# A change to a kernel

A Trainium2 kernel in Tile for eight cores. Each change is traced through the code before it is run; then its result is given, and at the end why.

## The reference

~~~python
import jax, jax.numpy as jnp
from jax import lax
import numpy as np
D_MODEL = 1024
BATCH = 1
SEQ = 1024
DEPTH = 1
HEAD_DIM = 64
FOX_HEADS = 8
DIL_GROUPS = ((128, 1), (512, 4), (2048, 16))
DIL_HEADS_PER_GROUP = 4
DIL_HEADS = DIL_HEADS_PER_GROUP * len(DIL_GROUPS)
D_FF = 4 * D_MODEL
ROPE_THETA = 500000.0
ROPE_DIM = HEAD_DIM // 4
Q_BLOCK = 128
EPS = 1e-6
NEG_INF = -1e30
FOX_W = FOX_HEADS * HEAD_DIM
DIL_W = DIL_HEADS * HEAD_DIM
DIL_OUT_W = DIL_HEADS_PER_GROUP * HEAD_DIM
IN_SPLIT_SIZES = (FOX_W, FOX_W, FOX_W, FOX_HEADS, DIL_W, DIL_W, DIL_W, D_MODEL, D_MODEL)
D_IN = sum(IN_SPLIT_SIZES)
kernel_name = 'hybrid_fox_dilated_gated_block'
def _rms_norm(x, g):
    xf = x.astype(jnp.float32)
    y = xf * lax.rsqrt(jnp.mean(xf * xf, axis=-1, keepdims=True) + EPS)
    return (y * g.astype(jnp.float32)).astype(x.dtype)
def _partial_rope(x, positions):
    half = ROPE_DIM // 2
    inv_freq = jnp.power(jnp.float32(ROPE_THETA), -jnp.arange(half, dtype=jnp.float32) * 2.0 / ROPE_DIM)
    ang = positions.astype(jnp.float32)[:, None] * inv_freq[None, :]
    cos = jnp.cos(ang)[None, :, None, :]
    sin = jnp.sin(ang)[None, :, None, :]
    xf = x.astype(jnp.float32)
    x1 = xf[..., :half]
    x2 = xf[..., half:ROPE_DIM]
    out = jnp.concatenate([x1 * cos - x2 * sin, x2 * cos + x1 * sin, xf[..., ROPE_DIM:]], axis=-1)
    return out.astype(x.dtype)
def _fox_attention(q, k, v, log_f):
    B, S, H, D = q.shape
    nb = S // Q_BLOCK
    scale = D ** -0.5
    F = jnp.cumsum(log_f, axis=1)
    F_k = jnp.transpose(F, (0, 2, 1))[:, :, None, :]
    k_pos = jnp.arange(S)
    q_blocks = jnp.swapaxes(q.reshape(B, nb, Q_BLOCK, H, D), 0, 1)
    F_blocks = jnp.swapaxes(F.reshape(B, nb, Q_BLOCK, H), 0, 1)
    def one_block(args):
        q_blk, F_blk, i = args
        s = jnp.einsum('bqhd,bkhd->bhqk', q_blk, k, preferred_element_type=jnp.float32) * scale
        s = s + jnp.transpose(F_blk, (0, 2, 1))[..., None] - F_k
        q_pos = i * Q_BLOCK + jnp.arange(Q_BLOCK)
        mask = k_pos[None, :] <= q_pos[:, None]
        s = jnp.where(mask[None, None], s, NEG_INF)
        p = jax.nn.softmax(s, axis=-1)
        return jnp.einsum('bhqk,bkhd->bqhd', p.astype(v.dtype), v)
    out = lax.map(one_block, (q_blocks, F_blocks, jnp.arange(nb)))
    return jnp.swapaxes(out, 0, 1).reshape(B, S, H, D)
def _dilated_group(q, k, v, window, dilation):
    B, S, H, D = q.shape
    L = S // dilation
    W = window // dilation
    blk = W
    Lp = -(-L // blk) * blk
    nb = Lp // blk
    N = B * dilation
    scale = D ** -0.5
    def to_sub(t):
        t = jnp.transpose(t.reshape(B, L, dilation, H, D), (0, 2, 1, 3, 4)).reshape(N, L, H, D)
        t = jnp.pad(t, ((0, 0), (0, Lp - L), (0, 0), (0, 0)))
        return t.reshape(N, nb, blk, H, D)
    def with_prev(t):
        prev = jnp.pad(t[:, :-1], ((0, 0), (1, 0), (0, 0), (0, 0), (0, 0)))
        return jnp.concatenate([prev, t], axis=2)
    qs = to_sub(q)
    k2 = with_prev(to_sub(k))
    v2 = with_prev(to_sub(v))
    s = jnp.einsum('nbqhd,nbkhd->nbhqk', qs, k2, preferred_element_type=jnp.float32) * scale
    a = jnp.arange(blk)
    kk = jnp.arange(2 * blk)
    bidx = jnp.arange(nb)
    diff = blk + a[:, None] - kk[None, :]
    key_idx = bidx[:, None] * blk - blk + kk[None, :]
    mask = ((diff >= 0) & (diff <= W))[None, :, :] & (key_idx >= 0)[:, None, :]
    s = jnp.where(mask[None, :, None], s, NEG_INF)
    m = jnp.max(s, axis=-1, keepdims=True)
    p = jnp.exp(s - m)
    denom = jnp.sum(p, axis=-1, keepdims=True)
    lse = (m + jnp.log(denom))[..., 0]
    out = jnp.einsum('nbhqk,nbkhd->nbqhd', (p / denom).astype(v.dtype), v2)
    out = out.reshape(N, Lp, H, D)[:, :L]
    out = jnp.transpose(out.reshape(B, dilation, L, H, D), (0, 2, 1, 3, 4)).reshape(B, S, H, D)
    lse = jnp.transpose(lse, (0, 1, 3, 2)).reshape(N, Lp, H)[:, :L]
    lse = jnp.transpose(lse.reshape(B, dilation, L, H), (0, 2, 1, 3)).reshape(B, S, H)
    return out, lse
def _dilated_mixture(q, k, v):
    outs, lses = [], []
    for g, (window, dilation) in enumerate(DIL_GROUPS):
        sl = slice(g * DIL_HEADS_PER_GROUP, (g + 1) * DIL_HEADS_PER_GROUP)
        o, lse = _dilated_group(q[:, :, sl], k[:, :, sl], v[:, :, sl], window, dilation)
        outs.append(o)
        lses.append(lse)
    outs = jnp.stack(outs, axis=0)
    alpha = jax.nn.softmax(jnp.stack(lses, axis=0), axis=0)
    return jnp.sum(alpha[..., None].astype(outs.dtype) * outs, axis=0)
def setup_float32(seed: int = 0) -> dict:
    key = jax.random.key(0)
    ks = jax.random.split(key, 12)
    f32 = jnp.float32
    def nrm(k, shape, fan_in):
        return jax.random.normal(k, shape, f32) * (fan_in ** -0.5)
    return {
        'x': jax.random.normal(ks[0], (BATCH, SEQ, D_MODEL), f32),
        'norm_attn_g': 1.0 + 0.02 * jax.random.normal(ks[1], (DEPTH, D_MODEL), f32),
        'w_in': nrm(ks[2], (DEPTH, D_MODEL, D_IN), D_MODEL),
        'b_forget': 2.0 + 0.5 * jax.random.normal(ks[3], (DEPTH, FOX_HEADS), f32),
        'w_branch_a': nrm(ks[4], (DEPTH, FOX_W, D_MODEL), FOX_W),
        'w_branch_b': nrm(ks[5], (DEPTH, DIL_OUT_W, D_MODEL), DIL_OUT_W),
        'w_out': nrm(ks[6], (DEPTH, D_MODEL, D_MODEL), D_MODEL),
        'norm_mlp_g': 1.0 + 0.02 * jax.random.normal(ks[7], (DEPTH, D_MODEL), f32),
        'w_up': nrm(ks[8], (DEPTH, D_MODEL, D_FF), D_MODEL),
        'w_down': nrm(ks[9], (DEPTH, D_FF, D_MODEL), D_FF),
        'norm_final_g': 1.0 + 0.02 * jax.random.normal(ks[10], (D_MODEL,), f32),
    }
def reference_float32(x, norm_attn_g, w_in, b_forget, w_branch_a, w_branch_b, w_out,
              norm_mlp_g, w_up, w_down, norm_final_g):
    B, S, _ = x.shape
    positions = jnp.arange(S)
    split_points = [int(v) for v in np.cumsum(IN_SPLIT_SIZES)[:-1]]
    for l in range(DEPTH):
        h = _rms_norm(x, norm_attn_g[l])
        proj = h @ w_in[l]
        qa, ka, va, fa, qb, kb, vb, ga, gb = jnp.split(proj, split_points, axis=-1)
        log_f = jax.nn.log_sigmoid(fa.astype(jnp.float32) + b_forget[l].astype(jnp.float32))
        oa = _fox_attention(qa.reshape(B, S, FOX_HEADS, HEAD_DIM),
                            ka.reshape(B, S, FOX_HEADS, HEAD_DIM),
                            va.reshape(B, S, FOX_HEADS, HEAD_DIM), log_f)
        qb = _partial_rope(qb.reshape(B, S, DIL_HEADS, HEAD_DIM), positions)
        kb = _partial_rope(kb.reshape(B, S, DIL_HEADS, HEAD_DIM), positions)
        ob = _dilated_mixture(qb, kb, vb.reshape(B, S, DIL_HEADS, HEAD_DIM))
        ya = oa.reshape(B, S, FOX_W) @ w_branch_a[l]
        yb = ob.reshape(B, S, DIL_OUT_W) @ w_branch_b[l]
        mixed = jax.nn.sigmoid(ga) * ya + jax.nn.sigmoid(gb) * yb
        x = x + mixed @ w_out[l]
        h = _rms_norm(x, norm_mlp_g[l])
        x = x + jnp.square(jax.nn.relu(h @ w_up[l])) @ w_down[l]
    return _rms_norm(x, norm_final_g)
_drawn_inputs = setup_float32
def setup_float32(seed=0):
    import zlib
    import numpy as np
    out = dict(_drawn_inputs(seed))
    spreads = {}
    factors = {'norm_attn_g': 6.822, 'norm_mlp_g': 8.932, 'norm_final_g': 8.483}
    for name, (base, spread) in spreads.items():
        noise = np.random.default_rng([zlib.crc32(name.encode()), seed]).standard_normal(out[name].shape)
        drawn = base * np.exp(spread * noise) if base else spread * noise
        out[name] = __import__('jax').numpy.asarray(drawn.astype(out[name].dtype))
    for name, factor in factors.items():
        out[name] = (out[name] * factor).astype(out[name].dtype)
    return out
def setup_inputs():
    return {k: jnp.asarray(v).astype(jnp.bfloat16) for k, v in setup_float32(0).items()}
def reference(**inputs):
    out = reference_float32(**{k: v.astype(jnp.float32) for k, v in inputs.items()})
    return jax.tree.map(lambda v: v.astype(jnp.bfloat16), out)
~~~

## The kernel

This version passes the check below. Parts that the changes do not touch are left out, as marked.

~~~python
import numpy as np
import concourse.bass as bass
from concourse import mybir
F32 = mybir.dt.float32
BF16 = mybir.dt.bfloat16
F16 = mybir.dt.float16
ACT = mybir.ActivationFunctionType
ALU = mybir.AluOpType
AX = mybir.AxisListType
NEG = -1.0e30
EPS = 1e-6
NW = 15
GROUPS = [list(range(8))]
def input_shard_spec():
    return {}
def _np_bf16():
    import ml_dtypes
    return ml_dtypes.bfloat16
def _tables():
    i = np.arange(128)
    tau = np.where(i < 64, 2 * i, 2 * (i - 64) + 1)
    m = np.arange(128)
    out = {}
    out["ident"] = np.eye(128)
    ok = tau[None, :] <= tau[:, None]
    out["fS"] = np.where(ok, 0, NEG)
    out["fT"] = np.where(ok.T, 0, NEG)
    d = m[:, None] - m[None, :]
    g2 = [np.where((d % 8 == 0) & (d + 128 * j >= 0), 0, NEG) for j in (3, 2, 1, 0)]
    g1 = [np.where((d % 2 == 0) & (d + 128 * j >= 0) & (d + 128 * j <= 256), 0, NEG) for j in (0, 1, 2)]
    MS, MT = [], []
    for p in range(2):
        g0 = {}
        for e in (-1, 0, 1):
            diff = (2 * m + p)[:, None] - (128 * e + tau)[None, :]
            g0[e] = np.where((diff >= 0) & (diff <= 128), 0, NEG)
        blocks = g2 + [g0[0], g0[1], g1[0], g1[1], g0[-1], g1[2]]
        MS.append(np.concatenate(blocks, 1))
        MT.append(np.concatenate([b.T for b in blocks], 1))
    out["MS"] = np.stack(MS)
    out["MT"] = np.stack(MT)
    inv = np.power(np.float32(500000.0), -np.arange(8, dtype=np.float32) * 2.0 / 16)
    def cs(t):
        a = (t.astype(np.float32)[..., None] * inv).astype(np.float32)
        c, s_ = np.cos(a), np.sin(a)
        return np.concatenate([c, c, s_, s_], -1).astype(np.float32)
    ropeA = cs(128 * np.arange(8)[None, :] + tau[:, None]).reshape(128, 256)
    ropeB = np.stack([cs(2 * (128 * np.arange(4)[None, :] + m[:, None]) + p).reshape(128, 128) for p in range(2)])
    tri = (tau[:, None] <= tau[None, :]).astype(np.float32)
    return out, np.concatenate([tri, np.ones((128, 128), np.float32), ropeA], 1), ropeB
def kernel(tc, ins, outs):
    nc = tc.nc
    x = ins["x"]
    w_in = ins["w_in"][0].rearrange("(k p) c -> p k c", p=128)
    wa_d = ins["w_branch_a"][0].rearrange("(k p) c -> p k c", p=128)
    wb_d = ins["w_branch_b"][0].rearrange("(k p) c -> p k c", p=128)
    wo_d = ins["w_out"][0].rearrange("(k p) c -> p k c", p=128)
    wu_d = ins["w_up"][0].rearrange("(k p) c -> p k c", p=128)
    wd_d = ins["w_down"][0].rearrange("(k p) c -> p k c", p=128)
    out = outs[0]
    bf = _np_bf16()
    tabs, tri_np, ropeB_np = _tables()
    inl = {k: nc.inline_tensor(np.ascontiguousarray(v.astype(bf)), name="tb_" + k) for k, v in tabs.items()}
    qk_np = np.zeros((64, 5632), np.float16)
    qk_np[1:4, 0:1024] = 64.0
    qk_np[0, 2048:4096] = 64.0
    inl_qk = nc.inline_tensor(qk_np, name="tb_qk")
    inl_tri = nc.inline_tensor(np.ascontiguousarray(tri_np.astype(np.float32)), name="tb_tri")
    inl_rb = nc.inline_tensor(np.ascontiguousarray(ropeB_np), name="tb_ropeb")
    from contextlib import ExitStack
    st = ExitStack()
    with st:
        cst = st.enter_context(tc.sbuf_pool(name="cst", bufs=1))
        wk = st.enter_context(tc.sbuf_pool(name="wk", bufs=1))
        w8 = st.enter_context(tc.sbuf_pool(name="w8", bufs=NW))
        ps = st.enter_context(tc.psum_pool(name="ps", bufs=2))
        BUFS = {"s": 3, "t": 2, "v": 1, "m": 1, "g": 1}
        def P(tag, name, shape=(128, 512), dt=F32):
            return ps.tile(list(shape), dt, name=name, tag=tag, bufs=BUFS[tag])
        def slot(name, shape, dt=BF16):
            return w8.tile(list(shape), dt, name=name, tag="w")
        ld = nc.sync.dma_start
        st.enter_context(tc.manual_schedule())
        chain = []
        def after(ins, name):
            tc.add_manual_dep(ins.ins, name, mybir.DependencyInfo(mybir.DependencyClass.Sync, mybir.DependencyReason.DATA),
                              reason="pace")
        def bulk(out_, in_, gate=None):
            n = out_.shape[1] // 2
            for h in range(2):
                d = ld(out=out_[:, h * n:(h + 1) * n, :], in_=in_[:, h * n:(h + 1) * n, :])
                if len(chain) >= 2:
                    after(d, chain[-2].ins.name)
                if gate is not None:
                    after(d, gate.ins.name)
                chain.append(d)
        xt = []
        def load_x(R, n=1):
            xv = x[0, R * 128:(R + n) * 128, :].rearrange("(r i w) d -> w i r d", w=2, i=64)
            for w in range(2):
                (nc.scalar.dma_start if w and R == 0 else ld)(out=xs_[R // 4][w * 64:(w + 1) * 64, R % 4:R % 4 + n, :], in_=xv[w])
            for q in range(R, R + n):
                xt.append(xs_[q // 4][:, q % 4, :])
        nc.scalar.preload_act_table_set("natural_log_exp_and_others")
        wz = wk.tile([128, 512], BF16, name="wz")
        nc.vector.memset(wz[:], 0.0)
        for i in range(8):
            pz = P("t", "pz")
            nc.tensor.matmul(pz[:], wz[:, 0:128], wz[:], start=True, stop=True)
        xs_ = [slot("xA", [128, 4, 1024]), slot("xB", [128, 4, 1024])]
        load_x(0)
        ident = cst.tile([128, 128], BF16, name="ident")
        ld(out=ident[:], in_=inl["ident"][:, :])
        g1v = cst.tile([128, 8], BF16, name="g1v")
        ld(out=g1v[:], in_=ins["norm_attn_g"][0].rearrange("(k p) -> p k", p=128))
        load_x(1)
        load_x(2, 2)
        pid = nc.sync.partition_id()
        par = pid % 2
        hj = pid // 2
        f64 = pid * 64
        j64 = hj * 64
        QB, KB, VB = 1544, 2312, 3080
        GA = 3848
        WA = slot("WA", [128, 8, 336])
        WB = slot("WB", [128, 8, 448])
        def lw(t, c, off, n=64):
            ld(out=t[:, :, c:c + n], in_=w_in[:, :, bass.ds(off, n)], allow_slow_non_contiguous=True)
        lw(WA, 0, j64 + VB)
        lw(WA, 64, f64 + 1024)
        lw(WA, 128, j64 + KB)
        lw(WA, 192, pid + 1536, 1)
        bfor = cst.tile([128, 1], BF16, name="bfor")
        ld(out=bfor[:], in_=ins["b_forget"][0:1, bass.ds(pid, 1)].to_broadcast([128, 1]))
        load_x(4, 2)
        load_x(6, 2)
        lw(WA, 208, f64)
        lw(WA, 272, f64 + 512)
        hTa = slot("hTa", [128, 4, 1024], F16)
        hTb = slot("hTb", [128, 4, 1024], F16)
        hown = slot("hown", [128, 8, 512], F16)
        def hk(k):
            return (hTa if k < 4 else hTb)[:, k % 4, :]
        idh = cst.tile([128, 128], F16, name="idh")
        nhalf = cst.tile([128, 1], F32, name="nhalf")
        epsv = cst.tile([128, 1], F32, name="epsv")
        nc.vector.memset(nhalf[:], -0.5)
        nc.vector.memset(epsv[:], EPS)
        nc.vector.tensor_copy(idh[:], ident[:])
        QK = cst.tile([128, 5632], F16, name="QK")
        qf, kf, k0 = QK[:, 0:1024], QK[:, 1024:2048], QK[:, 2048:3072]
        k1, k2 = QK[:, 3072:3584], QK[:, 3584:4096]
        qD = QK[:, 4096:5632].rearrange("p (g c) -> p g c", g=3)
        aA = cst.tile([128, 8, 216], F16, name="aA")
        aB = cst.tile([128, 4, 450], F16, name="aB")
        F4 = cst.tile([128, 8, 4], F16, name="F4")
        xrA = wk.tile([128, 8, 65], F32, name="xrA")
        xrB = wk.tile([128, 4, 5, 16], F32, name="xrB")
        zf = wk.tile([128, 8], F32, name="zf")
        one8 = wk.tile([128, 8], F32, name="one8")
        G = nc.gpsimd
        def memsets():
            G.memset(aA[:].rearrange("p r (a c) -> p r a c", a=3)[:, :, 0:2, 64:65], 1.0)
            G.memset(aB[:, :, 384:385], 1.0)
            G.memset(aB[:, :, 449:450], 1.0)
            G.memset(F4[:, :, 0:1], 64.0)
            G.memset(one8[:], 1.0)
        wd = []
        def load_wd(i, gate=None):
            n_, c = i // 4, i % 4
            t = slot("wd%d" % i, [128, 8, 512])
            bulk(t[:], wd_d[:, c * 8:(c + 1) * 8, n_ * 512:(n_ + 1) * 512], gate)
            wd.append(t)
        dgs = {}
        def stats(R):
            ss = wk.tile([128, 1], F32, name="ss", tag="ss", bufs=4)
            junk = wk.tile([128, 1024], BF16, name="junk", tag="junk", bufs=2)
            nc.scalar.activation(junk[:], xt[R], ACT.Square, accum_out=ss[:])
            rr = wk.tile([128, 1], F32, name="rs", tag="rs", bufs=4)
            if R < 2:
                nc.scalar.activation(rr[:], ss[:], ACT.Ln, bias=epsv[:], scale=1.0 / 1024)
                nc.scalar.activation(rr[:], rr[:], ACT.Exp, scale=-0.5)
            else:
                G.tensor_scalar(ss[:], ss[:], 1.0 / 1024, EPS, ALU.mult, ALU.add)
                G.tensor_tensor(rr[:], ss[:], nhalf[:], ALU.pow)
            dgs[R] = rr
        def diag(R):
            dg = wk.tile([128, 128], F16, name="dg", tag="dg", bufs=4)
            nc.vector.tensor_scalar(dg[:], ident[:], dgs[R][:], None, ALU.mult)
            dgs[R] = dg
        def flip(R):
            t, dg = xt[R], dgs[R]
            pa, pb = P("s", "pxa", (128, 4, 128)), P("s", "pxb", (128, 4, 128))
            for k in range(8):
                nc.tensor.matmul((pa if k < 4 else pb)[:, k % 4, :], t[:, k * 128:(k + 1) * 128], dg[:], start=True, stop=True)
            cols = slice(R * 128, (R + 1) * 128)
            nc.vector.tensor_tensor(hTa[:, :, cols], pa[:], g1v[:, 0:4].unsqueeze(2).to_broadcast([128, 4, 128]), ALU.mult)
            nc.vector.tensor_tensor(hTb[:, :, cols], pb[:], g1v[:, 4:8].unsqueeze(2).to_broadcast([128, 4, 128]), ALU.mult)
        def owncopy(R):
            G.tensor_copy(hown[:, 0:4, R * 64:(R + 1) * 64], hTa[:, :, bass.ds(pv * 64 + R * 128, 64)])
            G.tensor_copy(hown[:, 4:8, R * 64:(R + 1) * 64], hTb[:, :, bass.ds(pv * 64 + R * 128, 64)])
        def projA(R):
            pA = P("t", "pA")
            for k in range(8):
                nc.tensor.matmul(pA[:, 0:193], hk(k)[:, R * 128:(R + 1) * 128], WA[:, k, 0:193], start=(k == 0), stop=(k == 7))
            nc.scalar.copy(aA[:, R, :].rearrange("p (a c) -> p a c", a=3)[:, :, 0:64], pA[:, 0:192].rearrange("p (a c) -> p a c", a=3))
            nc.scalar.copy(xrA[:, R, :], pA[:, 128:193])
        def projQK(h):
            pq = P("s", "pq")
            for k in range(8):
                nc.tensor.matmul(pq[:], WA[:, k, 208:336], hk(k)[:, h * 512:(h + 1) * 512], start=(k == 0), stop=(k == 7))
            nc.scalar.mul(qf[0:64, h * 512:(h + 1) * 512], pq[0:64, :], 0.125)
            nc.vector.tensor_copy(kf[0:64, h * 512:(h + 1) * 512], pq[64:128, :])
        for i, o_ in enumerate((QB, QB + 256, QB + 512, KB + 256, KB + 512, VB + 256, VB + 512)):
            lw(WB, i * 64, j64 + o_)
        pv = nc.gpsimd.partition_id() % 2
        ld(out=QK[64:128, :], in_=inl_qk[:, :])
        rB = cst.tile([128, 4, 32], F32, name="rB")
        ld(out=rB[:].rearrange("p a b -> p (a b)"), in_=inl_rb[bass.ds(par, 1), :, :].rearrange("o p c -> (o p) c"))
        tri = cst.tile([128, 512], F32, name="tri")
        ld(out=tri[:], in_=inl_tri[:, :])
        def rope(xr, cos, sin, o1, o2, shp, nm, lo, hi):
            A_ = wk.tile(shp, F32, name="rpA" + nm)
            B_ = wk.tile(shp, F32, name="rpB" + nm)
            G.tensor_tensor(A_[:], xr, cos, ALU.mult)
            G.tensor_tensor(B_[:], xr, sin, ALU.mult)
            G.tensor_tensor(o1, lo(A_), hi(B_), ALU.subtract)
            G.tensor_tensor(o2, hi(A_), lo(B_), ALU.add)
        def projB(b):
            pB = [None]
            def part(k0_, k1_):
                if k0_ == 0:
                    pB[0] = P("s", "pB")
                for k in range(k0_, k1_):
                    nc.tensor.matmul(pB[0][:, 0:448], hown[:, k, b * 128:(b + 1) * 128], WB[:, k, :], start=(k == 0), stop=(k == 7))
                if k1_ == 8:
                    nc.scalar.copy(aB[:, b, 0:384], pB[0][:, 0:384])
                    nc.scalar.copy(aB[:, b, 385:449], pB[0][:, 384:448])
                    nc.scalar.copy(xrB[:, b], pB[0][:, 0:320].rearrange("p (h d) -> p h d", d=64)[:, :, 0:16])
                    qk = aB[:, b, 0:320].rearrange("p (h d) -> p h d", d=64)
                    rope(xrB[:, b], rB[:, b, 0:16].unsqueeze(1).to_broadcast([128, 5, 16]),
                         rB[:, b, 16:32].unsqueeze(1).to_broadcast([128, 5, 16]),
                         qk[:, :, 0:8], qk[:, :, 8:16], [128, 5, 16], "b", lambda t: t[:, :, 0:8], lambda t: t[:, :, 8:16])
            return [lambda: part(0, 4), lambda: part(4, 8)]
        fillB = [projB(b) for b in range(4)]
        for R in range(4):
            stats(R)
            if R == 1:
                memsets()
        diag(0)
        diag(1)
        flip(0)
        diag(2)
        flip(1)
        for R in range(7):
            if R + 3 < 8:
                diag(R + 3)
            if R + 2 < 8:
                flip(R + 2)
            projA(R)
            if R + 4 < 8:
                stats(R + 4)
            owncopy(R)
            if R == 5:
                projQK(0)
        owncopy(7)
        fS = cst.tile([128, 128], BF16, name="fS")
        fT = cst.tile([128, 128], BF16, name="fT")
        ld(out=fS[:], in_=inl["fS"][:, :])
        ld(out=fT[:], in_=inl["fT"][:, :])
        MS = cst.tile([128, 1280], BF16, name="MS")
        MT = cst.tile([128, 1280], BF16, name="MT")
        ld(out=MS[:], in_=inl["MS"][bass.ds(par, 1), :, :].rearrange("o p c -> (o p) c"))
        ld(out=MT[:], in_=inl["MT"][bass.ds(par, 1), :, :].rearrange("o p c -> (o p) c"))
        wgb = slot("wgb", [128, 4096])
        wg = wgb[:, 0:2048].rearrange("p (k c) -> p k c", c=256)
        wb = wgb[:, 2048:4096].rearrange("p (k c) -> p k c", c=1024)
        for i in range(2):
            ld(out=wg[:, :, i * 128:(i + 1) * 128], in_=w_in[:, :, bass.ds(pid * 128 + (GA + i * 1024), 128)])
        xo = cst.tile([128, 1024], BF16, name="xo")
        xv = x[0, bass.ds(pid * 128, 128), :].rearrange("(i w) d -> w i d", w=2)
        for w in range(2):
            ld(out=xo[w * 64:(w + 1) * 64, :], in_=xv[w])
        wa = slot("wa", [128, 4, 1024])
        bulk(wa[:], wa_d)
        bulk(wb, wb_d)
        wo = []
        for n_ in range(2):
            t = slot("wo%d" % n_, [128, 8, 512])
            bulk(t[:], wo_d[:, :, n_ * 512:(n_ + 1) * 512])
            wo.append(t)
        g2v = cst.tile([128, 8], BF16, name="g2v")
        ld(out=g2v[:], in_=ins["norm_mlp_g"][0].rearrange("(k p) -> p k", p=128))
        gfv = cst.tile([128, 1024], BF16, name="gfv")
        ld(out=gfv[:], in_=ins["norm_final_g"][:].unsqueeze(0).to_broadcast([128, 1024]))
        wu = []
        def load_wu(c, gate=None):
            t = slot("wu%d" % c, [128, 8, 512])
            bulk(t[:], wu_d[:, :, c * 512:(c + 1) * 512], gate)
            wu.append(t)
        for c in range(4):
            load_wu(c)
        projA(7)
        rA = tri[:, 256:512].rearrange("p (r c) -> p r c", c=32)
        rope(xrA[:, :, 0:16], rA[:, :, 0:16], rA[:, :, 16:32], aA[:, :, 144:152], aA[:, :, 152:160], [128, 8, 16], "a",
             lambda t: t[:, :, 0:8], lambda t: t[:, :, 8:16])
        az = wk.tile([128, 8], F32, name="az")
        nc.vector.tensor_scalar(zf[:].unsqueeze(2), xrA[:, :, 64:65], bfor[:], None, ALU.add)
        nc.vector.tensor_scalar(az[:], zf[:], -1.0, None, ALU.mult)
        nc.vector.tensor_tensor(az[:], az[:], zf[:], ALU.min)
        nc.scalar.activation(az[:], az[:], ACT.Exp)
        nc.scalar.activation(az[:], az[:], ACT.Ln, bias=1.0)
        nc.scalar.preload_act_table_set("exp_and_others")
        lf = wk.tile([128, 8], F32, name="lf")
        nc.vector.scalar_tensor_tensor(lf[:], zf[:], 0.0, az[:], ALU.min, ALU.subtract)
        cs = wk.tile([128, 8], F32, name="cs")
        nc.vector.tensor_tensor_scan(cs[:], one8[:], lf[:], 0.0, ALU.mult, ALU.add)
        nc.vector.tensor_tensor(cs[:], cs[:], lf[:], ALU.subtract)
        projQK(1)
        load_wu(4)
        load_wu(5)
        pF = P("m", "pF")
        nc.tensor.matmul(pF[:, 0:8], tri[:, 0:128], lf[:], start=True, stop=False)
        nc.tensor.matmul(pF[:, 0:8], tri[:, 128:256], cs[:], start=False, stop=True)
        nF = wk.tile([128, 8], F32, name="nF")
        nc.vector.tensor_scalar(nF[:], pF[:, 0:8], -1.0 / 64, None, ALU.mult)
        for i in range(3):
            nc.vector.tensor_copy(F4[:, :, 1 + i], nF[:])
            if i < 2:
                nc.vector.tensor_tensor(nF[:], nF[:], F4[:, :, 1 + i], ALU.subtract)
        for f in fillB[0]:
            f()
        fill = fillB[1] + fillB[2] + fillB[3]
        gS = cst.tile([128, 8, 256], F16, name="gS")
        def gates(a, h):
            pg = [None]
            def part(k0_, k1_):
                if k0_ == 0:
                    pg[0] = P("s" if a == 0 else "g", "pg")
                for k in range(k0_, k1_):
                    nc.tensor.matmul(pg[0][:], wg[:, k, a * 128:(a + 1) * 128], hk(k)[:, h * 512:(h + 1) * 512], start=(k == 0), stop=(k == 7))
                if k1_ == 8:
                    nc.scalar.activation(gS[:, h * 4:h * 4 + 4, a * 128:(a + 1) * 128], pg[0][:].rearrange("p (s t) -> p s t", s=4), ACT.Tanh, scale=0.5)
            return [lambda: part(0, 4), lambda: part(4, 8)]
        for a in range(2):
            for h in range(2):
                fill += gates(a, h)
        def run_fill(n):
            for _ in range(min(n, len(fill))):
                fill.pop(0)()
        for h in range(2):
            pr = P("t", "pr")
            for b in range(4):
                nc.tensor.matmul(pr[64:68, b * 128:(b + 1) * 128], F4[:, h * 4 + b, :], idh[:], start=True, stop=True)
            (nc.scalar.copy if h else nc.vector.tensor_copy)(kf[64:68, h * 512:(h + 1) * 512], pr[64:68, :])
        def trK0():
            pt0 = P("v", "pt0", (128, 1024), F16)
            for R in range(8):
                nc.tensor.transpose(pt0[0:64, R * 128:(R + 1) * 128], aA[:, R, 144:208], idh[:])
            nc.scalar.copy(k0[0:64, :], pt0[0:64, :])
        def trB1():
            pt1 = P("v", "pt1", (128, 1024), F16)
            pt3 = P("m", "pt3", (128, 1024), F16)
            for b in range(4):
                nc.tensor.transpose(pt1[:, b * 128:(b + 1) * 128], aB[:, b, 0:128], idh[:])
                nc.tensor.transpose(pt3[:, b * 128:(b + 1) * 128], aB[:, b, 128:256], idh[:])
            nc.scalar.mul(qD[0:64, 0, :], pt1[0:64, 0:512], 0.125)
            nc.scalar.mul(qD[0:64, 1, :], pt1[64:128, 0:512], 0.125)
            nc.vector.tensor_scalar(qD[0:64, 2, :], pt3[0:64, 0:512], 0.125, None, ALU.mult)
            nc.vector.tensor_copy(k1[0:64, :], pt3[64:128, 0:512])
        def trB2():
            pt2 = P("v", "pt2", (128, 1024), F16)
            for b in range(4):
                nc.tensor.transpose(pt2[0:64, b * 128:(b + 1) * 128], aB[:, b, 256:320], idh[:])
            nc.vector.tensor_copy(k2[0:64, :], pt2[0:64, 0:512])
        po_cur = {}
        oF = cst.tile([64, 1024], BF16, name="oF")
        oD = cst.tile([64, 512], BF16, name="oD")
        def put_mrow(mx, q_ap, ncol):
            negm = wk.tile([128, 1], F16, name="negm", tag="negm", bufs=4)
            if ncol == 1:
                nc.vector.tensor_scalar(negm[:], mx[:, 0:1], -1.0 / 64, None, ALU.mult)
            elif ncol == 2:
                nc.vector.tensor_scalar(negm[:], mx[:, 0:1], mx[:, 1:2], -1.0 / 64, ALU.max, ALU.mult)
            else:
                nc.vector.tensor_scalar(mx[:, 0:1], mx[:, 0:1], mx[:, 1:2], None, ALU.max)
                nc.vector.tensor_scalar(negm[:], mx[:, 0:1], mx[:, 2:3], -1.0 / 64, ALU.max, ALU.mult)
            return negm
        class Fox:
            def __init__(self, b):
                self.b = b
            def s(self):
                b = self.b
                n = 128 * (b + 1)
                mx = wk.tile([128, 4], F32, name="mx", tag="mx", bufs=4)
                nb_ = 0
                for c0 in range(0, n, 512):
                    w_ = min(512, n - c0)
                    t = P("s", "sf")
                    last = c0 + w_ == n
                    nc.tensor.matmul(t[:, 0:w_], qf[:, b * 128:(b + 1) * 128], kf[:, c0:c0 + w_], start=True, stop=not last)
                    if last:
                        nc.tensor.matmul(t[:, w_ - 128:w_], ident[:], fS[:], start=False, stop=True)
                    nc.vector.reduce_max(mx[:, nb_:nb_ + 1], t[:, 0:w_], axis=AX.X)
                    nb_ += 1
                self.negm = put_mrow(mx, None, nb_)
            def m(self):
                pm = P("m", "pm")
                nc.tensor.matmul(pm[64:65, 0:128], self.negm[:], idh[:], start=True, stop=True)
                nc.scalar.copy(qf[64:65, self.b * 128:(self.b + 1) * 128], pm[64:65, 0:128])
            def t(self):
                b = self.b
                self.p = []
                for c0 in range(0, b + 1, 4):
# ... lines 415 to 421 left out
                    pT = wk.tile([128, 512], BF16, name="pT", tag="pT", bufs=8)
                    nc.scalar.activation(pT[:, 0:(e - c0) * 128], t[:, 0:(e - c0) * 128], ACT.Exp)
                    self.p.append(pT)
            def v(self):
                b = self.b
                po = P("v", "poF", (128, 65))
                for kt in range(b + 1):
                    nc.tensor.matmul(po[:], self.p[kt // 4][:, (kt % 4) * 128:(kt % 4 + 1) * 128], aA[:, kt, 72:137],
                                     start=(kt == 0), stop=(kt == b))
                fin_o(po, otF, b)
        otF = wk.tile([128, 8, 64], BF16, name="otF")
        otD = wk.tile([128, 4, 64], BF16, name="otD")
        def fin_o(po, ot, b):
            rc = wk.tile([128, 1], F32, name="rc1", tag="rc1", bufs=4)
            nc.vector.reciprocal(rc[:], po[:, 64:65])
            nc.vector.tensor_scalar(ot[:, b, :], po[:, 0:64], rc[:], None, ALU.mult)
        def flip_o(ot, dst, b0, b1):
            pt = P("s", "pto", (128, 1024), BF16)
            for b in range(b0, b1):
                nc.tensor.transpose(pt[0:64, (b - b0) * 128:(b - b0 + 1) * 128], ot[:, b, :], ident[:])
            nc.vector.tensor_copy(dst[:, b0 * 128:b1 * 128], pt[0:64, 0:(b1 - b0) * 128])
        class Dil:
# ... lines 444 to 455 left out
            def chunks(self):
                for c0 in range(0, len(self.it), 4):
                    yield c0, self.it[c0:c0 + 4]
            def s(self):
                b = self.b
                mx = wk.tile([128, 4], F32, name="mx", tag="mx", bufs=4)
                nb_ = 0
                for c0, its in self.chunks():
                    t = P("s", "sd")
                    w_ = 128 * len(its)
                    for i, (kk, ko, g, vv) in enumerate(its):
                        nc.tensor.matmul(t[:, i * 128:(i + 1) * 128], qD[:, g, b * 128:(b + 1) * 128], kk[:, ko:ko + 128], start=True, stop=True)
                    jk = wk.tile([128, 512], BF16, name="jk", tag="junk", bufs=2)
                    nc.vector.tensor_tensor_reduce(jk[:, 0:w_], t[:, 0:w_], MS[:, self.m0 + c0 * 128:self.m0 + c0 * 128 + w_], 1.0, -3.0e38,
                                                   ALU.add, ALU.max, accum_out=mx[:, nb_:nb_ + 1])
                    nb_ += 1
                self.negm = put_mrow(mx, None, nb_)
            def m(self):
                pm = P("m", "pmD")
                nc.tensor.matmul(pm[64:65, 0:128], self.negm[:], idh[:], start=True, stop=True)
                nc.scalar.copy(qD[64:65, :, self.b * 128:(self.b + 1) * 128], pm[64:65, 0:128].unsqueeze(1).to_broadcast([1, 3, 128]))
            def t(self):
                b = self.b
                self.p = []
                for c0, its in self.chunks():
# ... lines 481 to 487 left out
                    pT = wk.tile([128, 512], BF16, name="pT", tag="pT", bufs=8)
                    nc.scalar.activation(pT[:, 0:w_], t[:, 0:w_], ACT.Exp)
                    self.p.append(pT)
            def v(self):
                b = self.b
                po = P("v", "poD", (128, 65))
                n = len(self.it)
                for i, (kk, ko, g, vv) in enumerate(self.it):
                    nc.tensor.matmul(po[:], self.p[i // 4][:, (i % 4) * 128:(i % 4 + 1) * 128], vv, start=(i == 0), stop=(i == n - 1))
                fin_o(po, otD, b)
        def a2a(dst, src):
            with tc.collective(replica_groups=GROUPS, shared_outs=[dst], sems=1) as cc:
                (recv,) = cc.sems
                cc.remote_dma_broadcast_einops(dst, src, remote_sem=recv, rearrange="R p S f -> S p R f")
                cc.wait_inc(recv, 16, acquire=[dst])
        gR = cst.tile([128, 8, 256], F16, name="gR")
        rF = cst.tile([64, 8, 128], BF16, name="rF")
        rD = cst.tile([64, 8, 64], BF16, name="rD")
        pkF = wk.tile([128, 4, 128], BF16, name="pkF")
        def pack_f():
            rFv = rF[:].rearrange("p (i a) f -> p i a f", a=2)
            nc.vector.tensor_copy(pkF[64:128], rFv[:, :, 1])
            nc.vector.tensor_copy(pkF[0:64], rFv[:, :, 0])
        items = [Fox(b) for b in range(8)] + [Dil(b) for b in (3, 2, 1, 0)]
        N_ = len(items)
        ys = []
        def ya_part(h):
            t = P("s", "ya", (128, 4, 128))
            for r in range(4):
                c = (h * 4 + r) * 128
                for k in range(4):
                    nc.tensor.matmul(t[:, r, :], wa[:, k, c:c + 128], pkF[:, k, :], start=(k == 0), stop=(k == 3))
            ys.append(t)
        id2 = cst.tile([128, 128], BF16, name="id2")
        G.tensor_scalar(id2[:], ident[:], 2.0, None, ALU.mult)
        pos = []
        def seeds():
            for h in range(2):
                t = P("t", "pw", (128, 4, 128))
                for r in range(4):
                    c = (h * 4 + r) * 128
                    nc.tensor.matmul(t[:, r, :], xo[:, c:c + 128], id2[:], start=(r == 0), stop=False)
                pos.append(t)
        pre = {4: trK0, 5: trB1, 6: trB2, 7: lambda: flip_o(otF, oF, 0, 4), 10: lambda: flip_o(otF, oF, 4, 8),
               13: lambda: flip_o(otD, oD, 1, 4)}
        for i in range(N_ + 2):
# ... lines 534 to 536 left out
                items[i].s()
            if i in pre:
                pre[i]()
            run_fill(2 if i < 4 else 1)
            if i == 12:
                pack_f()
                ya_part(0)
            if 2 <= i:
                items[i - 2].v()
# ... lines 546 to 549 left out
            if i == 11:
                run_fill(99)
                a2a(gR[:], gS[:])
        flip_o(otD, oD, 0, 1)
# ... lines 554 to 556 left out
        m1 = wk.tile([128, 8, 128], BF16, name="m1", tag="xt", bufs=3)
        m2 = wk.tile([128, 8, 128], BF16, name="m2", tag="xt", bufs=3)
        mixT = wk.tile([128, 8, 128], BF16, name="mixT", tag="xt", bufs=3)
        pkD = wk.tile([128, 2, 128], BF16, name="pkD")
        rDv = rD[:].rearrange("p (i a w) f -> p i a w f", a=2, w=2)
        pkDv = pkD[:].rearrange("p i (w f) -> p i w f", w=2)
        def gate(dst, h, a, t):
            hs = slice(h * 4, h * 4 + 4)
            nc.vector.scalar_tensor_tensor(dst[:, hs], gR[:, hs, a * 128:(a + 1) * 128], 1.0, t[:], ALU.add, ALU.mult)
# ... lines 566 to 589 left out
        x1g = wk.tile([128, 8, 128], BF16, name="x1g", tag="xt", bufs=3)
        x1h = wk.tile([128, 8, 128], F16, name="x1h", tag="xt", bufs=3)
        g2h = cst.tile([128, 8], F32, name="g2h")
# ... lines 593 to 600 left out
        x1t = wk.tile([128, 1024], F32, name="x1t", tag="f4", bufs=2)
        ss2 = wk.tile([128, 1], F32, name="ss2")
        r2 = wk.tile([128, 1], F32, name="r2")
        pus = {}
        def up(c, k0_, k1_):
            if k0_ == 0:
                pus[c] = P("s", "pu", (128, 4, 128))
            for f in range(4):
                for k in range(k0_, k1_):
                    nc.tensor.matmul(pus[c][:, f, :], wu[c][:, k, f * 128:(f + 1) * 128], x1g[:, k, :], start=(f == 0 and k == 0), stop=(f == 3 and k == 7))
        up(0, 0, 4)
        up(1, 0, 4)
        for c in range(8):
            up(c, 4 if c < 2 else 0, 8)
            pu = pus[c]
            ur = wk.tile([128, 4, 128], F32, name="ur", tag="rc", bufs=2)
            nc.scalar.activation(ur[:], pu[:], ACT.Relu)
            nc.vector.tensor_tensor(uT[:, c * 4:c * 4 + 4, :], ur[:], ur[:], ALU.mult)
            if c == 1:
# ... lines 620 to 624 left out
                junk = wk.tile([128, 1024], BF16, name="junk", tag="junk", bufs=2)
# ... lines 626 to 630 left out
        rall = cst.tile([128, 8, 1], F32, name="rall")
        ss3 = wk.tile([128, 3], F32, name="ss3")
        r3 = wk.tile([128, 1], F32, name="r3")
        sd = wk.tile([128, 1024], BF16, name="sd", tag="xt", bufs=3)
        x2 = wk.tile([128, 1024], F32, name="x2", tag="f4", bufs=2)
# ... lines 636 to 639 left out
        with tc.collective(replica_groups=GROUPS, shared_outs=[ally0[:], ally1[:], rall[:]], sems=4) as cc:
            sems = cc.sems
            for j, (c0, w_) in enumerate(pieces):
# ... lines 643 to 647 left out
                junk = wk.tile([128, 1024], BF16, name="junk", tag="junk", bufs=2)
# ... lines 649 to 658 left out
            for j in range(3):
                cc.wait_inc(sems[j], 16, acquire=[dsts[j]])
            cc.wait_inc(sems[3], 16, acquire=[rall[:]])
        ov = out[0].rearrange("(s i w) d -> w i s d", i=64, w=2)
        ys = [slot("y0", [128, 4, 1024]), slot("y1", [128, 4, 1024])]
        done = 0
        for R in range(8):
# ... lines 666 to 675 left out
~~~

## The check

Each version is built for the chip and then run in the instruction-level simulator with its race detector on. The run must end, and the outputs must be finite and agree with the reference within bounds. A version can fail by a data race, a semaphore race, a deadlock, NaN or inf, wrong values, a read of memory that it has not written, or a refusal by the build. The simulator fills memory that was never written with NaN and refuses most reads of bytes that still belong to an earlier tile. Tile gives a tile its slot at its first write; tiles of one tag take their slots in the order in which the code first writes them, while other ready work may be reordered; a deadlock over slots is found when the kernel is built.

## Change 1, to the kernel above

~~~diff
--- before.py
+++ after.py
@@ -12,7 +12,7 @@
 NW = 15
 GROUPS = [list(range(8))]
 def input_shard_spec():
-    return {}
+    return {"x": (None, ("core_a", "core_b", "hbm"), None)}
 def _np_bf16():
     import ml_dtypes
     return ml_dtypes.bfloat16
@@ -61,10 +61,6 @@
     bf = _np_bf16()
     tabs, tri_np, ropeB_np = _tables()
     inl = {k: nc.inline_tensor(np.ascontiguousarray(v.astype(bf)), name="tb_" + k) for k, v in tabs.items()}
-    qk_np = np.zeros((64, 5632), np.float16)
-    qk_np[1:4, 0:1024] = 64.0
-    qk_np[0, 2048:4096] = 64.0
-    inl_qk = nc.inline_tensor(qk_np, name="tb_qk")
     inl_tri = nc.inline_tensor(np.ascontiguousarray(tri_np.astype(np.float32)), name="tb_tri")
     inl_rb = nc.inline_tensor(np.ascontiguousarray(ropeB_np), name="tb_ropeb")
     from contextlib import ExitStack
@@ -94,27 +90,20 @@
                 if gate is not None:
                     after(d, gate.ins.name)
                 chain.append(d)
-        xt = []
-        def load_x(R, n=1):
-            xv = x[0, R * 128:(R + n) * 128, :].rearrange("(r i w) d -> w i r d", w=2, i=64)
-            for w in range(2):
-                (nc.scalar.dma_start if w and R == 0 else ld)(out=xs_[R // 4][w * 64:(w + 1) * 64, R % 4:R % 4 + n, :], in_=xv[w])
-            for q in range(R, R + n):
-                xt.append(xs_[q // 4][:, q % 4, :])
         nc.scalar.preload_act_table_set("natural_log_exp_and_others")
         wz = wk.tile([128, 512], BF16, name="wz")
         nc.vector.memset(wz[:], 0.0)
         for i in range(8):
             pz = P("t", "pz")
             nc.tensor.matmul(pz[:], wz[:, 0:128], wz[:], start=True, stop=True)
-        xs_ = [slot("xA", [128, 4, 1024]), slot("xB", [128, 4, 1024])]
-        load_x(0)
+        xo = cst.tile([128, 1024], BF16, name="xo")
+        xv = x[0].rearrange("(i w) d -> w i d", w=2)
+        ld(out=xo[0:64, :], in_=xv[0])
+        nc.scalar.dma_start(out=xo[64:128, :], in_=xv[1])
         ident = cst.tile([128, 128], BF16, name="ident")
         ld(out=ident[:], in_=inl["ident"][:, :])
         g1v = cst.tile([128, 8], BF16, name="g1v")
-        ld(out=g1v[:], in_=ins["norm_attn_g"][0].rearrange("(k p) -> p k", p=128))
-        load_x(1)
-        load_x(2, 2)
+        nc.gpsimd.dma_start(out=g1v[:], in_=ins["norm_attn_g"][0].rearrange("(k p) -> p k", p=128))
         pid = nc.sync.partition_id()
         par = pid % 2
         hj = pid // 2
@@ -132,15 +121,14 @@
         lw(WA, 192, pid + 1536, 1)
         bfor = cst.tile([128, 1], BF16, name="bfor")
         ld(out=bfor[:], in_=ins["b_forget"][0:1, bass.ds(pid, 1)].to_broadcast([128, 1]))
-        load_x(4, 2)
-        load_x(6, 2)
         lw(WA, 208, f64)
         lw(WA, 272, f64 + 512)
-        hTa = slot("hTa", [128, 4, 1024], F16)
-        hTb = slot("hTb", [128, 4, 1024], F16)
+        hTa = slot("hTa", [128, 4096], F16)
+        hTb = slot("hTb", [128, 4096], F16)
         hown = slot("hown", [128, 8, 512], F16)
-        def hk(k):
-            return (hTa if k < 4 else hTb)[:, k % 4, :]
+        HC = [t[:, i * 2048:(i + 1) * 2048].rearrange("p (r f) -> p r f", r=8) for t in (hTa, hTb) for i in range(2)]
+        def hk(k, r0, r1):
+            return HC[k // 2][:, r0:r1, (k % 2) * 128:(k % 2 + 1) * 128]
         idh = cst.tile([128, 128], F16, name="idh")
         nhalf = cst.tile([128, 1], F32, name="nhalf")
         epsv = cst.tile([128, 1], F32, name="epsv")
@@ -171,50 +159,76 @@
             t = slot("wd%d" % i, [128, 8, 512])
             bulk(t[:], wd_d[:, c * 8:(c + 1) * 8, n_ * 512:(n_ + 1) * 512], gate)
             wd.append(t)
-        dgs = {}
-        def stats(R):
-            ss = wk.tile([128, 1], F32, name="ss", tag="ss", bufs=4)
-            junk = wk.tile([128, 1024], BF16, name="junk", tag="junk", bufs=2)
-            nc.scalar.activation(junk[:], xt[R], ACT.Square, accum_out=ss[:])
-            rr = wk.tile([128, 1], F32, name="rs", tag="rs", bufs=4)
-            if R < 2:
-                nc.scalar.activation(rr[:], ss[:], ACT.Ln, bias=epsv[:], scale=1.0 / 1024)
-                nc.scalar.activation(rr[:], rr[:], ACT.Exp, scale=-0.5)
-            else:
-                G.tensor_scalar(ss[:], ss[:], 1.0 / 1024, EPS, ALU.mult, ALU.add)
-                G.tensor_tensor(rr[:], ss[:], nhalf[:], ALU.pow)
-            dgs[R] = rr
-        def diag(R):
-            dg = wk.tile([128, 128], F16, name="dg", tag="dg", bufs=4)
-            nc.vector.tensor_scalar(dg[:], ident[:], dgs[R][:], None, ALU.mult)
-            dgs[R] = dg
-        def flip(R):
-            t, dg = xt[R], dgs[R]
-            pa, pb = P("s", "pxa", (128, 4, 128)), P("s", "pxb", (128, 4, 128))
-            for k in range(8):
-                nc.tensor.matmul((pa if k < 4 else pb)[:, k % 4, :], t[:, k * 128:(k + 1) * 128], dg[:], start=True, stop=True)
-            cols = slice(R * 128, (R + 1) * 128)
-            nc.vector.tensor_tensor(hTa[:, :, cols], pa[:], g1v[:, 0:4].unsqueeze(2).to_broadcast([128, 4, 128]), ALU.mult)
-            nc.vector.tensor_tensor(hTb[:, :, cols], pb[:], g1v[:, 4:8].unsqueeze(2).to_broadcast([128, 4, 128]), ALU.mult)
-        def owncopy(R):
-            G.tensor_copy(hown[:, 0:4, R * 64:(R + 1) * 64], hTa[:, :, bass.ds(pv * 64 + R * 128, 64)])
-            G.tensor_copy(hown[:, 4:8, R * 64:(R + 1) * 64], hTb[:, :, bass.ds(pv * 64 + R * 128, 64)])
-        def projA(R):
-            pA = P("t", "pA")
-            for k in range(8):
-                nc.tensor.matmul(pA[:, 0:193], hk(k)[:, R * 128:(R + 1) * 128], WA[:, k, 0:193], start=(k == 0), stop=(k == 7))
-            nc.scalar.copy(aA[:, R, :].rearrange("p (a c) -> p a c", a=3)[:, :, 0:64], pA[:, 0:192].rearrange("p (a c) -> p a c", a=3))
-            nc.scalar.copy(xrA[:, R, :], pA[:, 128:193])
-        def projQK(h):
-            pq = P("s", "pq")
-            for k in range(8):
-                nc.tensor.matmul(pq[:], WA[:, k, 208:336], hk(k)[:, h * 512:(h + 1) * 512], start=(k == 0), stop=(k == 7))
-            nc.scalar.mul(qf[0:64, h * 512:(h + 1) * 512], pq[0:64, :], 0.125)
-            nc.vector.tensor_copy(kf[0:64, h * 512:(h + 1) * 512], pq[64:128, :])
+        sq = wk.tile([128, 2], F32, name="sq")
+        rs1 = wk.tile([128, 1], F32, name="rs1")
+        junk = wk.tile([128, 1024], BF16, name="junk", tag="junk", bufs=2)
+        jk0 = wk.tile([128, 1024], BF16, name="jk0", tag="junk", bufs=2)
+        nc.scalar.activation(junk[:, 0:512], xo[:, 0:512], ACT.Square, accum_out=sq[:, 0:1])
+        nc.vector.tensor_tensor_reduce(jk0[:, 0:512], xo[:, 512:1024], xo[:, 512:1024], 1.0, 0.0, ALU.mult, ALU.add, accum_out=sq[:, 1:2])
+        nc.vector.tensor_scalar(sq[:, 1:2], sq[:, 1:2], 1.0 / 1024, EPS, ALU.mult, ALU.add)
+        nc.scalar.activation(rs1[:], sq[:, 0:1], ACT.Ln, bias=sq[:, 1:2], scale=1.0 / 1024)
+        nc.scalar.activation(rs1[:], rs1[:], ACT.Exp, scale=-0.5)
+        g1f = cst.tile([128, 8], F32, name="g1f")
+        nc.vector.tensor_copy(g1f[:], g1v[:])
+        dg = wk.tile([128, 128], F16, name="dg")
+        nc.vector.tensor_scalar(dg[:], ident[:], rs1[:], None, ALU.mult)
+        hs_ = wk.tile([128, 8, 128], F16, name="hsend")
+        px = [P("s", "px", (128, 4, 128)) for _ in range(2)]
+        for k in (0, 1, 4, 5, 2, 3, 6, 7):
+            nc.tensor.matmul(px[k // 4][:, k % 4, :], xo[:, k * 128:(k + 1) * 128], dg[:], start=True, stop=True)
+        for c in (0, 1):
+            nc.vector.tensor_tensor(hs_[:, 2 * c:2 * c + 2, :], px[0][:, 2 * c:2 * c + 2, :],
+                                    g1f[:, 2 * c:2 * c + 2].unsqueeze(2).to_broadcast([128, 2, 128]), ALU.mult)
+        for k in range(4, 8):
+            nc.scalar.activation(hs_[:, k, :], px[1][:, k % 4, :], ACT.Copy, scale=g1f[:, k:k + 1])
+        pAs = [P(t, "pA", (128, 2, 193)) for t in ("s", "t", "v", "m")]
+        pqs = [P(t, "pq", (128, 4, 128)) for t in ("t", "g")]
+        def evacA(j):
+            cp = nc.scalar.copy if j % 2 == 0 else nc.vector.tensor_copy
+            R = slice(2 * j, 2 * j + 2)
+            cp(xrA[:, R, :], pAs[j][:, :, 128:193])
+            cp(aA[:, R, :].rearrange("p r (a c) -> p r a c", a=3)[:, :, :, 0:64], pAs[j][:, :, 0:192].rearrange("p r (a c) -> p r a c", a=3))
+        def chunk(c):
+            first = None
+            for R in range(8):
+                for k in (2 * c, 2 * c + 1):
+                    i_ = nc.tensor.matmul(pAs[R // 2][:, R % 2, :], hk(k, R, R + 1)[:, 0, :], WA[:, k, 0:193],
+                                          start=(k == 0 and R % 2 == 0), stop=(k == 7 and R % 2 == 1))
+                    first = first or i_
+                if c == 3 and R % 2 == 1:
+                    evacA(R // 2)
+            for h in range(2):
+                for k in (2 * c, 2 * c + 1):
+                    nc.tensor.matmul(pqs[h][:], WA[:, k, 208:336], hk(k, 4 * h, 4 * h + 4), start=(k == 0), stop=(k == 7))
+            return first
+        def evacQK(h):
+            q_ = pqs[h][:].rearrange("p r t -> p (r t)")
+            nc.scalar.mul(qf[0:64, h * 512:(h + 1) * 512], q_[0:64, :], 0.125)
+            nc.vector.tensor_copy(kf[0:64, h * 512:(h + 1) * 512], q_[64:128, :])
+        pv = nc.gpsimd.partition_id() % 2
+        with tc.collective(replica_groups=GROUPS, shared_outs=[hTa[:], hTb[:]], sems=4) as cc:
+            sems = cc.sems
+            for c in range(4):
+                cc.remote_dma_broadcast_einops(HC[c], hs_[:, 2 * c:2 * c + 2, :].rearrange("p k t -> p (k t)"), remote_sem=sems[c],
+                                               repeat="R p f -> S p R f")
+            G.memset(QK[64:128, :], 0.0)
+            G.memset(QK[64:68, 0:1024], 64.0)
+            G.memset(QK[64:65, 0:1024], 0.0)
+            G.memset(QK[64:65, 2048:4096], 64.0)
+            memsets()
+            for c in range(4):
+                cc.wait_inc(sems[c], 16, acquire=[HC[c]])
+                G.tensor_copy(hown[:, 2 * c:2 * c + 2, :].rearrange("p k (r i) -> p r k i", i=64),
+                              HC[c].rearrange("p r (k t) -> p r k t", k=2)[:, :, :, bass.ds(pv * 64, 64)])
+                f_ = chunk(c)
+                if c == 1:
+                    gateWB = f_
+        for h in range(2):
+            evacQK(h)
         for i, o_ in enumerate((QB, QB + 256, QB + 512, KB + 256, KB + 512, VB + 256, VB + 512)):
-            lw(WB, i * 64, j64 + o_)
-        pv = nc.gpsimd.partition_id() % 2
-        ld(out=QK[64:128, :], in_=inl_qk[:, :])
+            d = ld(out=WB[:, :, i * 64:(i + 1) * 64], in_=w_in[:, :, bass.ds(j64 + o_, 64)], allow_slow_non_contiguous=True)
+            if i == 0:
+                after(d, gateWB.ins.name)
         rB = cst.tile([128, 4, 32], F32, name="rB")
         ld(out=rB[:].rearrange("p a b -> p (a b)"), in_=inl_rb[bass.ds(par, 1), :, :].rearrange("o p c -> (o p) c"))
         tri = cst.tile([128, 512], F32, name="tri")
@@ -243,27 +257,6 @@
                          qk[:, :, 0:8], qk[:, :, 8:16], [128, 5, 16], "b", lambda t: t[:, :, 0:8], lambda t: t[:, :, 8:16])
             return [lambda: part(0, 4), lambda: part(4, 8)]
         fillB = [projB(b) for b in range(4)]
-        for R in range(4):
-            stats(R)
-            if R == 1:
-                memsets()
-        diag(0)
-        diag(1)
-        flip(0)
-        diag(2)
-        flip(1)
-        for R in range(7):
-            if R + 3 < 8:
-                diag(R + 3)
-            if R + 2 < 8:
-                flip(R + 2)
-            projA(R)
-            if R + 4 < 8:
-                stats(R + 4)
-            owncopy(R)
-            if R == 5:
-                projQK(0)
-        owncopy(7)
         fS = cst.tile([128, 128], BF16, name="fS")
         fT = cst.tile([128, 128], BF16, name="fT")
         ld(out=fS[:], in_=inl["fS"][:, :])
@@ -277,10 +270,6 @@
         wb = wgb[:, 2048:4096].rearrange("p (k c) -> p k c", c=1024)
         for i in range(2):
             ld(out=wg[:, :, i * 128:(i + 1) * 128], in_=w_in[:, :, bass.ds(pid * 128 + (GA + i * 1024), 128)])
-        xo = cst.tile([128, 1024], BF16, name="xo")
-        xv = x[0, bass.ds(pid * 128, 128), :].rearrange("(i w) d -> w i d", w=2)
-        for w in range(2):
-            ld(out=xo[w * 64:(w + 1) * 64, :], in_=xv[w])
         wa = slot("wa", [128, 4, 1024])
         bulk(wa[:], wa_d)
         bulk(wb, wb_d)
@@ -300,7 +289,8 @@
             wu.append(t)
         for c in range(4):
             load_wu(c)
-        projA(7)
+        load_wu(4)
+        load_wu(5)
         rA = tri[:, 256:512].rearrange("p (r c) -> p r c", c=32)
         rope(xrA[:, :, 0:16], rA[:, :, 0:16], rA[:, :, 16:32], aA[:, :, 144:152], aA[:, :, 152:160], [128, 8, 16], "a",
              lambda t: t[:, :, 0:8], lambda t: t[:, :, 8:16])
@@ -316,9 +306,7 @@
         cs = wk.tile([128, 8], F32, name="cs")
         nc.vector.tensor_tensor_scan(cs[:], one8[:], lf[:], 0.0, ALU.mult, ALU.add)
         nc.vector.tensor_tensor(cs[:], cs[:], lf[:], ALU.subtract)
-        projQK(1)
-        load_wu(4)
-        load_wu(5)
+        fillB[0][0]()
         pF = P("m", "pF")
         nc.tensor.matmul(pF[:, 0:8], tri[:, 0:128], lf[:], start=True, stop=False)
         nc.tensor.matmul(pF[:, 0:8], tri[:, 128:256], cs[:], start=False, stop=True)
@@ -328,9 +316,9 @@
             nc.vector.tensor_copy(F4[:, :, 1 + i], nF[:])
             if i < 2:
                 nc.vector.tensor_tensor(nF[:], nF[:], F4[:, :, 1 + i], ALU.subtract)
-        for f in fillB[0]:
-            f()
-        fill = fillB[1] + fillB[2] + fillB[3]
+        fillB[0][1]()
+        fillB[1][0]()
+        fill = [fillB[1][1]] + fillB[2] + fillB[3]
         gS = cst.tile([128, 8, 256], F16, name="gS")
         def gates(a, h):
             pg = [None]
@@ -338,7 +326,7 @@
                 if k0_ == 0:
                     pg[0] = P("s" if a == 0 else "g", "pg")
                 for k in range(k0_, k1_):
-                    nc.tensor.matmul(pg[0][:], wg[:, k, a * 128:(a + 1) * 128], hk(k)[:, h * 512:(h + 1) * 512], start=(k == 0), stop=(k == 7))
+                    nc.tensor.matmul(pg[0][:].rearrange("p (s t) -> p s t", s=4), wg[:, k, a * 128:(a + 1) * 128], hk(k, 4 * h, 4 * h + 4), start=(k == 0), stop=(k == 7))
                 if k1_ == 8:
                     nc.scalar.activation(gS[:, h * 4:h * 4 + 4, a * 128:(a + 1) * 128], pg[0][:].rearrange("p (s t) -> p s t", s=4), ACT.Tanh, scale=0.5)
             return [lambda: part(0, 4), lambda: part(4, 8)]
@@ -537,9 +525,10 @@
                 items[i].s()
             if i in pre:
                 pre[i]()
-            run_fill(2 if i < 4 else 1)
+            run_fill(2 if i == 0 else 1)
+            if i == 11:
+                pack_f()
             if i == 12:
-                pack_f()
                 ya_part(0)
             if 2 <= i:
                 items[i - 2].v()
~~~

### Trace

1. Hunks in order.
 - `input_shard_spec` shards x over three named axes.
 - `qk_np` and its inline table go.
 - `load_x`, `xA` and `xB` go; `xo` is loaded at the start, and `g1v` comes through the GpSimd queue.
 - `hTa` and `hTb` become flat with views `HC[0..3]`; `hk` takes a row range.
 - `stats/diag/flip/owncopy/projA/projQK` are replaced by a local norm, `hsend`, a four-semaphore broadcast, and `chunk/evacA/evacQK`.
 - The WB loads are gated; QK rows are filled by memsets.
 - Fill order, `load_wu(4/5)`, the gate operands and `pack_f` move.

2. Do the rows and tokens agree? `x[0].rearrange("(i w) d -> w i d", w=2)` on 128 local rows gives two blocks of 64, the layout the old `xo` took from `pid * 128`. Source R lands in `HC[c][:, R, :]`, so shard order must equal `partition_id` order. The Trainium skill does not say how the axis names map to core numbers. This stays an open risk, without a line that contradicts it.

3. Norm. ScalarE puts the sum of squares of columns 0..511 in `sq[:, 0:1]`; VectorE puts that of 512..1023 in `sq[:, 1:2]`, then `sq[:, 1:2]` becomes s1/1024 + EPS. `Ln` with `scale=1.0 / 1024` and that bias gives ln(mean + EPS), and `Exp` with -0.5 gives the reciprocal root. Its function is `func(scale * in + bias)`, with pointer biases allowed, as the ScalarE page of the Trainium skill states. Both columns are written before their reads, and the engine crossings are tile dependencies.

4. Transposes. `px[k // 4][:, k % 4, :]` is 128 x 128, four per 2 KiB bank, each `start=True, stop=True`. Clearing the bits does not erase data, so k=2 leaves k=0 and k=1 intact. Nothing accumulates across them. VectorE evacuates px[0] in two writes of two k each, ScalarE px[1] in four with `scale=g1f[:, k:k + 1]`; `g1f` is fp32 and copied beforehand. `hsend` is fully written: k 0..3 and 4..7.

5. Does `chunk` lose a partial sum with two row blocks in one bank? `pAs[j]` holds 2 * 193 * 4 = 1544 bytes. Trip c=0, R=0: k=0 starts and clears the bank's bits; k=1 adds. R=1: k=0 has `start` False, its columns 193..385 have clear bits, so it overwrites; k=1 adds. Middle c=2: k=4 and 5 add. Last c=3: k=7 with R odd stops, after which `evacA(R // 2)` reads both halves. The Trainium skill's PSUM page names this as a working idiom: one first flag per bank, disjoint columns.

6. PSUM slots. `s` has px0, px1, pA; `t` has pA, pq; `v`, `m` have pA; `g` has pq: eight banks in all, matching BUFS 3+2+1+1+1. The `pz` tiles precede in `t` and end. `evacA` and `evacQK` release all before `pB`, `pF` and `pr` write. Each `evacA(j)` uses one engine on one bank, after that bank's matmuls; `evacQK` puts ScalarE and VectorE on one bank, in different partition halves, as `projQK` did, and the quadrants differ.

7. Broadcast and views. `HC[0]` is hTa columns 0..2047 viewed [128, 8, 256]; `HC[3]` is hTb's second half. Sources are [128, 256] F16, destinations the same dtype. `hk(7, 4, 8)` takes HC[3], rows 4..7, columns 128..255, shape [128, 4, 128], matching `pqs[h]`. `hk(5, R, R+1)[:, 0, :]` is the 128 x 128 stationary. Each `wait_inc(sems[c], 16, acquire=[HC[c]])` precedes the `hown` copy and `chunk(c)` which read only HC[c]. One semaphore per piece, so no increment of another piece meets the wait.

8. `hown`: both sides have shape [128, 8, 2, 64], and column R*64 + i equals the old `owncopy` column. `pv` is now defined above its use. The copy is SBUF to SBUF on GpSimd, which is legal.

9. QK fill. Zero rows 64..127; rows 64..67 columns 0..1023 to 64; row 64 there back to 0; row 64 columns 2048..4095 to 64. That yields rows 65..67 at 64, the old table exactly. Overlapping writes all sit on partitions of one Q7 core, and the negm and F4 row copies come later.

10. Slots of tag `w`: WA, hTa, hTb, hown, WB, wgb, wa, wo0, wo1, wu0..wu5 make 15, equal to NW. Nothing has to wait for a release by this point, so the earlier `load_wu(4)` and `load_wu(5)` cannot block. WB's gate is a chunk-1 matmul, which needs WA and peers' sends; of loaded data those sends need only xo, ident and g1v. No cycle runs back through WB.

11. Fill. The list has 1 + 2 + 2 + 8 = 13 entries; two at i=0 and one for i=1..11 consume 13. `projB(3)` finishes at i=3, ahead of `trB1` at i=5. At i=7 the open gate tile (a=0, h=1) holds an `s` slot while two `sf` and one `pto` are needed. Does that block? The `sf` tiles are released by `reduce_max`, independently of the gate's second part, and slots come from a free pool, so `pto` takes a freed one.

12. `pack_f` at i=11 reads `rF`. The sender `oF` is complete after `flip_o(otF, oF, 4, 8)` at i=10. The exchange into `rF` is in left-out lines (546 to 549 come after this point in each iteration); it must run at i=10 for the read to be covered. Those lines are not guessed at; nothing printed contradicts it.

13. Space. Growth in `wk` is chiefly `hsend` at 2048 bytes, less three 256-byte `dg` buffers. The total cannot be formed.

14. Weighing. No certain fault was found. Open points are the shard order and the unseen `rF` exchange. The riskiest new access is the read of `HC[c]` inside the collective, closed by `cc.wait_inc(sems[c], 16, acquire=[HC[c]])`; the shared-bank sums are closed by `start=(k == 0 and R % 2 == 0)`. The forecast is a pass.

Verdict before the run: it passes the check (chance of passing: 72 in 100).

### Result

The version passed the check.

## Why change 1 passed

A near version produced NaN or inf:

~~~text
concourse.bass_interp.WorkerFailure: Worker process crashed during simulation: 1 (exit code 1), 2 (exit code 1), 3 (exit code 1), 4 (exit code 1), 5 (exit code 1), 6 (exit code 1), 7 (exit code 1), 8 (exit code 1)
Worker 1 raised bass_rust.NonfiniteError: rc1_515 has 128 nonfinite elements, 100%
(The other workers' errors are in this exception's `raised`, and on stderr.)
~~~

From that version to this one:

~~~diff
--- before.py
+++ after.py
@@ -214,4 +214,5 @@
             G.memset(QK[64:128, :], 0.0)
             G.memset(QK[64:68, 0:1024], 64.0)
+            G.memset(QK[64:65, 0:1024], 0.0)
             G.memset(QK[64:65, 2048:4096], 64.0)
             memsets()
~~~

The near version breaks at row 64 of the query half of `QK`. `G.memset(QK[64:68, 0:1024], 64.0)` covers it along with rows 65..67, though the removed table set only `qk_np[1:4, 0:1024] = 64.0` and left row 0 at zero. `Fox.s` multiplies all rows of `qf` before `Fox.m` writes `qf[64:65]`. Opposite it, `kf` row 64 is 64, from `G.memset(F4[:, :, 0:1], 64.0)` through `pr`.

Left at 64, every score in `s` gains 64 * 64 = 4096, so `put_mrow` returns -(max + 4096)/64. `m` then overwrites the row, so the extra 4096 is in the maximum but no longer in the scores. The `ACT.Exp` in `t` sees arguments near -4096 or lower and gives 0, `po[:, 64:65]` sums to 0, and `nc.vector.reciprocal(rc[:], po[:, 64:65])` gives inf in all 128 rows. That matches `rc1_515 has 128 nonfinite elements, 100%`; that this is a Fox tile is likely, since the message names no head and part of `t` is left out. `qD` row 64 stays zero from the first memset.

The added `G.memset(QK[64:65, 0:1024], 0.0)` restores the zero. The rule comes from the code: a row later holding the negated maximum must be zero while that maximum is taken.

On a chip. No chip run of this version is shown, and a pass in the simulator leaves that open.

The trace in hindsight. The forecast was right. Step 9 decided it: it ran the four memsets in order and found the old table's contents, including "row 64 there back to 0". It did not say what reads that zero, namely `Fox.s` ahead of `Fox.m`, and step 14 ranked `HC[c]` as the riskiest read instead. Step 12 rested on left-out lines for the `rF` exchange, and step 2 left the shard order open; the pass settles both for the simulator.

To carry over. When a constant table is replaced by overlapping memsets, rebuild each row's final value in program order, and find any row read before its real contents arrive. Here a row reserved for a negated maximum must be zero while the maximum is computed.
